# A change to a kernel

A Trainium2 kernel in Tile. Each change is traced through the code before it is run; then its result is given, and at the end why.

## The inputs

From the reference program:

~~~python
D_MODEL = 1024
BATCH = 1
SEQ = 256
DEPTH = 2
GRID_W = 64
CTX_LEN = 256
HEAD_DIM = 64
D_MIX = D_MODEL
D_RWKV = D_MIX // 2
D_CONV = D_MIX // 4
D_FOURIER = D_MIX - D_RWKV - D_CONV
N_RWKV_HEADS = D_RWKV // HEAD_DIM
N_CONV_GROUPS = D_CONV // HEAD_DIM
N_FOURIER_GROUPS = D_FOURIER // HEAD_DIM
D_DECAY_LORA = 64
D_AAA_LORA = 64
D_GATE_LORA = 128
D_FF = 2816
N_EXPERTS = 8
TOP_K = 2
D_FF_EXPERT = 3584
N_DENSE = (DEPTH + 1) // 2
N_MOE = DEPTH // 2
NORM_EPS = 1e-6
GN_EPS = 64e-5
POS_BASE = 10000.0
COL_SIZES = (D_RWKV, D_RWKV, D_DECAY_LORA, D_DECAY_LORA, D_AAA_LORA, D_AAA_LORA, D_RWKV, D_GATE_LORA,
             D_CONV, D_CONV, D_CONV, D_FOURIER)
D_STATE_COLS = 2 * D_RWKV + 2 * D_DECAY_LORA + 2 * D_AAA_LORA
D_IN = 4 * D_RWKV // 2 * 1 + D_RWKV + 2 * D_DECAY_LORA + 2 * D_AAA_LORA + D_GATE_LORA + 3 * D_CONV + D_FOURIER
kernel_name = "hybrid_rwkv7_shortconv_fourier_moe_dit"
_first_inputs = setup_inputs
_narrow_inputs = setup_inputs
~~~

The reference program's inputs, by name, type and shape:

~~~text
x: float32 [1, 256, 1024]
c: float32 [1, 1024]
ctx: float32 [1, 256, 1024]
c_ctx: float32 [1024]
ada_w: float32 [2, 1024, 6144]
ada_b: float32 [2, 6144]
norm_g: float32 [2, 4, 1024]
w_in: float32 [2, 1024, 2944]
w_out: float32 [2, 1024, 1024]
rwkv_mu: float32 [2, 2, 3, 512]
rwkv_mu_w: float32 [2, 2, 64]
rwkv_mu_a: float32 [2, 2, 64]
rwkv_w0: float32 [2, 2, 512]
rwkv_w2: float32 [2, 2, 64, 512]
rwkv_a0: float32 [2, 2, 512]
rwkv_a2: float32 [2, 2, 64, 512]
rwkv_g2: float32 [2, 128, 512]
rwkv_k_k: float32 [2, 512]
rwkv_k_a: float32 [2, 512]
rwkv_r_k: float32 [2, 8, 64]
rwkv_gn_w: float32 [2, 512]
rwkv_gn_b: float32 [2, 512]
conv_w: float32 [2, 3, 256]
ffn_w_gate: float32 [1, 1024, 2816]
ffn_w_up: float32 [1, 1024, 2816]
ffn_w_down: float32 [1, 2816, 1024]
router_w: float32 [1, 1024, 8]
router_b: float32 [1, 8]
moe_w_gate: float32 [1, 8, 1024, 3584]
moe_w_up: float32 [1, 8, 1024, 3584]
moe_w_down: float32 [1, 8, 3584, 1024]
~~~

## The kernel

This version passes the check below. Parts that the changes do not touch are left out, as marked.

~~~python
import math
from contextlib import ExitStack
import numpy as np
import concourse.bass as bass
import concourse.tile as tile
from concourse import mybir
F32 = mybir.dt.float32
F32R = mybir.dt.float32r
I32 = mybir.dt.int32
AF = mybir.ActivationFunctionType
OP = mybir.AluOpType
AX = mybir.AxisListType
PSUM = bass.MemoryType.PSUM
D = 1024
S = 256
NH = 8
HD = 64
DIN = 2944
DFF = 2816
NE = 8
DFE = 3584
EPS = 1e-6
GN_EPS = 64e-5
KAPPA = math.exp(-0.5)
CAPS = [192, 160, 128, 96, 64, 64, 32, 32]
# ... lines 26 to 52 left out
    def ax(n):
        an = (np.arange(n, dtype=f)[:, None] * omega[None]).astype(f).astype(np.float64)
        return np.concatenate([np.sin(an), np.cos(an)], -1).astype(f)
# ... lines 56 to 66 left out
class K:
    def __init__(self, nc, tc, A, out, dbg=None, stop=None):
        self.nc, self.tc, self.A, self.out = nc, tc, A, out
        self.dbg = dbg or {}
        self.stop = stop
        self.n = 0
        self.mc = {}
    def nm(self, s):
        self.n += 1
        return f"{s}_{self.n}"
    def pool(self, name, side="left", bufs=1):
        return self.tc.tile_pool(name=name, bufs=bufs, side=side, reuse_waits="tile")
    def ps(self, name="ps", tag="ch"):
        return self.psum.tile([128, 512], F32, name=self.nm(name), tag=tag, bufs={"ps": 1, "ch": 1, "sc": 2, "iv": 2, "fl": 2}[tag])
    def T(self, pool, shape, tag, dt=F32, bufs=None):
        return pool.tile(shape, dt, name=self.nm(tag), tag=tag, bufs=bufs)
    def split(self, hi, lo, src, eng=None):
        self.nc.scalar.activation(hi, src, AF.Copy)
        (eng or self.nc.vector).tensor_tensor(lo, src, hi.bitcast(F32), op=OP.subtract)
    def mm3(self, ps, lh, ll, rh, rl, first, last):
        mm = self.nc.tensor.matmul
        mm(ps, lhsT=lh, rhs=rh, start=first, stop=False)
        mm(ps, lhsT=lh, rhs=rl, start=False, stop=False)
        mm(ps, lhsT=ll, rhs=rh, start=False, stop=last)
    def mm(self, ps, l, r, start=True, stop=True):
        self.nc.tensor.matmul(ps, lhsT=l, rhs=r, start=start, stop=stop)
    def tr(self, ps, src, n=128):
        self.nc.tensor.transpose(ps, src, self.ident[0:n, 0:n])
    def dump(self, name, ap):
        if name in self.dbg:
            self.nc.sync.dma_start(self.dbg[name], ap)
    def go(self):
        with ExitStack() as st:
            self.st = st
            self.const = st.enter_context(self.pool("const"))
            self.dram = st.enter_context(self.tc.tile_pool(name="dram", bufs=1, space=bass.MemoryType.DRAM))
            self.psp = ExitStack()
            self.psum = self.psp.enter_context(self.tc.tile_pool(name="psum", bufs=4, space=PSUM, reuse_waits="tile"))
            self.start()
            self.trunk()
    def chk(self, name):
        return self.stop == name
    def start(self):
        nc, A = self.nc, self.A
        c = {}
        for name, shape in (("ident", [128, 128]), ("mask", [128, 128]), ("cent", [128, 128]), ("half", [128, 32]), ("rest", [128, 2]), ("reset", [128, 512])):
            t = self.const.tile(shape, mybir.dt.bfloat16 if name == "reset" else F32, name="k_" + name)
# ... lines 114 to 121 left out
        self.ada = self.const.tile([128, 8, 32], F32, name="ada")
# ... lines 123 to 133 left out
    def params(self, l):
        nc, A = self.nc, self.A
        pr = self.const.tile([68, 128], F32, name=f"pr{l}", tag="pr")
# ... lines 137 to 151 left out
        P = self.const.tile([128, 68], F32, name=f"P{l}", tag="P")
        nc.vector.tensor_copy(P, p[:, 0:68])
        Q = self.const.tile([128, 68], F32, name=f"Q{l}", tag="Q")
        nc.vector.tensor_scalar(Q, P, -1.0, 1.0, op0=OP.mult, op1=OP.add)
        R = self.const.tile([128, 68], F32, name=f"R{l}", tag="R")
        nc.vector.tensor_scalar(R, P, 2.0, None, op0=OP.mult)
        H = self.const.tile([128, 68], F32, name=f"H{l}", tag="H")
        nc.vector.tensor_scalar(H, P, 0.5, None, op0=OP.mult)
        G = self.const.tile([128, 68], F32, name=f"G{l}", tag="G")
# ... lines 161 to 163 left out
        self.w2 = lp.tile([128, 512], F32, name=f"w2_{l}", tag="w2")
        d(self.w2, A["rwkv_w2"][l].rearrange("d r c -> (d r) c"))
        self.a2 = lp.tile([128, 512], F32, name=f"a2_{l}", tag="a2")
# ... lines 167 to 172 left out
        self.rones = lp.tile([128, 4, 128], F32, name=f"rones{l}", tag="rones")
        self.ksum = lp.tile([128, 4, 32], F32, name=f"ksum{l}", tag="ksum")
# ... lines 175 to 178 left out
        for i, name in enumerate(("rwkv_k_k", "rwkv_gn_w")):
# ... lines 180 to 183 left out
            w = lp.tile([128, 512], F32R, name=f"hb{l}{i}", tag=f"hb{i}")
            self.stack(w, u, t, 1)
            self.hb.append(w)
    def stack(self, out, hi, x, i):
        self.nc.scalar.activation(hi, x, AF.Copy)
        self.nc.vector.scalar_tensor_tensor(out, hi.bitcast(F32), self.c["rest"][:, i:i + 1], x, op0=OP.mult, op1=OP.add)
# ... lines 190 to 194 left out
        def rows(tag, fill, one):
            t = self.T(pool, [128, 512], tag, bufs=None if keep else 2)
            eng.memset(t, fill)
            for s in range(2):
                one(t, s)
            return t
        def bias():
            t = rows("br" if keep else "u", 0.0, lambda t, s: load(t[s::32], A["ada_b"][l, 2048 * g:2048 * g + 2048].rearrange("(j n) -> j n", n=512)))
            if g != 1:
                h = slice(64, 128) if g == 0 else slice(0, 64)
                eng.tensor_scalar(t[h], t[h], 1.0, 0.0, op0=OP.add, op1=OP.add)
            return t
        def weight(t, s):
            for i, j in (((0, 2),), ((1, 0),), ((2, 0), (3, 2)))[g]:
                load(t[32 * j + s:32 * j + s + 33:32], A["norm_g"][l, i].rearrange("(j n) -> j n", n=512))
# ... lines 210 to 227 left out
    def mod_cols(self, name, ar, j0, tag="ch"):
        nc = self.nc
        t = self.const.tile([128, 2, 4, 2], F32, name=self.nm(name), tag=name)
        p = self.ps("mc", tag)
        for m in range(4):
            self.tr(p[:, 128 * m:128 * m + 128], ar[:, 128 * m:128 * m + 128])
        v = p.rearrange("p (m j r) -> p j m r", m=4, r=32)
        nc.vector.tensor_copy(t, v[:, j0:j0 + 2, :, 0:2])
        return t.rearrange("p h m s -> p (h m) s")
    def row(self, t, l, g, j, s):
        self.nc.sync.dma_start(t, self.ard[l, g][32 * j + s:32 * j + s + 1].to_broadcast([128, 512]))
        return t
    def rstd(self, pool, ss, n, eps, tag):
        nc = self.nc
        t = self.T(pool, list(ss.shape), tag)
        nc.vector.tensor_scalar(t, ss, 1.0 / n, eps, op0=OP.mult, op1=OP.add)
        nc.scalar.activation(t, t, AF.Sqrt)
        nc.vector.reciprocal(t, t)
        return t
    def rms(self, pool, x):
        ss = self.T(pool, [128, len(x)], "ss")
        for i, t in enumerate(x):
            junk = self.T(pool, [128, D], "junk")
            self.nc.scalar.activation(junk, t, AF.Square, accum_out=ss[:, i:i + 1])
        return self.rstd(pool, ss, D, EPS, "rs")
# ... lines 253 to 290 left out
    def trunk(self):
        nc, A = self.nc, self.A
        dt = lambda n, shape: self.dram.tile(shape, F32, name=n)
# ... lines 294 to 302 left out
        self.acc = {}
# ... lines 304 to 328 left out
        def fill(l, s, h, ms):
            for m in ms:
                self.in_proj(l, s, self.fp, *h, (m,), 4, ("fl",), 3, 2)
                next(side, None)
        def ada(*gs, tags=("hi", "lo")):
            for q in gs:
                yield from self.adaln(*q, self.fp, tags=tags)
        todo = (self.xd[1][0] if "xb0" in self.dbg else None)
# ... lines 337 to 456 left out
    def router(self, sc, sh, R):
        nc, V, A = self.nc, self.nc.vector, self.A
        t = self.const.tile([128, 80], F32, name="router")
# ... lines 460 to 474 left out
    def halves(self, x, R):
        nc = self.nc
        ss = self.T(self.const, [128, 2, 2], "hss", bufs=2)
        for h in range(2):
            for t in range(2):
                nc.scalar.activation(R["wl"]([128, 512]), x(t, h), AF.Square, accum_out=ss[:, h, t:t + 1])
        nc.vector.tensor_tensor(ss[:, 0], ss[:, 0], ss[:, 1], op=OP.add)
        return self.rstd(self.const, ss[:, 0], D, EPS, "hrs")
    def squares(self, x, R):
        ss = self.T(self.fp, [128, 2], "oss", bufs=2)
        for t in range(2):
            self.nc.scalar.activation(R["w"]([128, D]), x[t], AF.Square, accum_out=ss[:, t:t + 1])
        return self.rstd(self.fp, ss, D, EPS, "ors")
    def residual(self, s, y, x, gate, R):
        nc = self.nc
        r = self.squares(y, R)
        l, g, j0 = gate
        for h in range(2):
            ns = slice(512 * h, 512 * h + 512)
            p = self.row(R["u"]([128, 512]), l, g, j0 + h, s)
            for t in range(2):
                nc.vector.scalar_tensor_tensor(y[t][:, ns], y[t][:, ns], r[:, t:t + 1], p, op0=OP.mult, op1=OP.mult)
                nc.vector.tensor_tensor(x[t][:, ns], x[t][:, ns], y[t][:, ns], op=OP.add)
# ... lines 498 to 527 left out
    def cols(self, l, g, j0, tag="fl"):
        n = f"mc{l}{g}{j0}"
        if n not in self.mc:
            ar = self.T(self.fp, [128, 512], "u", bufs=2)
            self.nc.sync.dma_start(ar, self.ard[l, g])
            self.mc[n] = self.mod_cols(n, ar, j0, tag)
        return self.mc[n]
    def modulate(self, h, hi, lo, x, sc, sh):
        nc = self.nc
        nc.scalar.activation(hi, x, AF.Identity, scale=sc, bias=sh)
        nc.vector.tensor_scalar(h, x, sc, sh, op0=OP.mult, op1=OP.add)
        nc.vector.tensor_tensor(lo, h, hi.bitcast(F32), op=OP.subtract)
    def dumpx(self, name):
        if name in self.dbg:
            for s in range(2):
                self.nc.sync.dma_start(self.dbg[name][:, 2 * s:2 * s + 2], self.xd[int(name[1] == "b")][s])
# ... lines 544 to 562 left out
    def mix(self, l, s):
        nc, A, zd, yd, pool = self.nc, self.A, self.zds[l], self.yds[l], self.fp
        V, GP, P = nc.vector, nc.gpsimd, self.P
# ... lines 566 to 608 left out
        nc.scalar.activation(g, g, AF.Tanh, scale=0.5)
        GP.tensor_scalar(g, g, 0.5, 0.5, op0=OP.mult, op1=OP.add)
        nc.gpsimd.dma_start(yd[:, s, 4], g)
    def rwkv_start(self):
        self.todo = [(l, s, g, (l, s) != (1, 0)) for l in range(2) for s in range(2) for g in range(2)]
        self.pr, self.at = {}, {}
        self.wide, self.nt = False, 0
# ... lines 616 to 628 left out
    def bank(self, i):
        return ("ps", self.pb)[i]
    def tmp(self, a=4, dt=F32):
        self.nt = (self.nt + 1) % 8
        shape = [128, a, 512 // a]
        if self.wide and self.nt in (2, 5):
            return self.T(self.fp, shape, {2: "ah", 5: "y"}[self.nt], dt)
        return self.T(self.pre, shape, "t", dt, 5)
    def region(self, g, d):
        return slice(128 * g, 128 * g + 128) if d == 0 else slice(128 * (1 - g), 128 * (1 - g) + 128)
    def rd(self, ap, d):
        return ap if d == 0 else ap[..., ::-1]
    def window(self, s, g, d, m, n, tag, pt=slice(0, 128), bufs=2):
        t0 = self.region(g, d).start
        w = self.T(self.pre, [128, n, 130], tag, bufs=bufs)
        self.nc.sync.dma_start(w[pt], self.zd[m:m + n, pt, s, t0:t0 + 130].rearrange("m p n -> p m n"))
        return w
    def lerp(self, out, w, i, d, pt=slice(0, 128)):
        tmp = self.T(self.pre, [128, 128], "ltmp", bufs=2)
        self.nc.scalar.activation(tmp[pt], w[pt, 1:129], AF.Copy, scale=self.Q[pt, i:i + 1])
        self.nc.vector.scalar_tensor_tensor(self.rd(out, d), w[pt, 2 * d:2 * d + 128], self.P[pt, i:i + 1], tmp[pt],
                                            op0=OP.mult, op1=OP.add)
# ... lines 651 to 684 left out
    def prelim(self, s, g, d, want):
        nc, pre = self.nc, self.pre
        P, H, G = self.P, self.H, self.G
        V, GP = nc.vector, nc.gpsimd
# ... lines 689 to 707 left out
        V.tensor_scalar(sg, sg, 0.5, 0.5, op0=OP.mult, op1=OP.add)
# ... lines 709 to 715 left out
        nc.scalar.activation(di, cum, AF.Exp, scale=KAPPA)
# ... lines 717 to 727 left out
        V.scalar_tensor_tensor(t1, v8(ag), 1.0, di, op0=OP.add, op1=OP.mult)
# ... lines 729 to 757 left out
    def scores(self, i):
        nc, rw = self.nc, self.rw
        prep, n = self.pr[i], 128 if self.todo[i][3] else 64
        AT = self.T(rw, [128, 2, 2, 2, 4, 128], "AT", bufs=2)
# ... lines 762 to 775 left out
        self.at[i] = AT
    def scan(self, i):
# ... lines 778 to 780 left out
        V = nc.vector
        Y = self.T(rw, [128, 2, 4, 128], "Y") if want else None
# ... lines 783 to 787 left out
                p_ = self.ps("V", "sc")
# ... lines 789 to 856 left out
    def readout(self, l, s, g, Y):
        nc, pre = self.nc, self.pre
        V = nc.vector
# ... lines 860 to 874 left out
    def inverse(self, AT):
        nc, rw = self.nc, self.rw
        V = nc.vector
        NU = 32
# ... lines 879 to 898 left out
        W = self.T(rw, [64, NU, 32], "T32")
# ... lines 900 to 916 left out
    def out_proj(self, l, s, big=False, alt=False, wide=None):
# ... lines 918 to 924 left out
        y = []
        def units(ns, tags, k2s, ps):
            for k2 in k2s:
                for n in ns:
# ... lines 929 to 931 left out
                    for i in range(2):
                        k = (4 + 2 * k2 + i) % 8
                        wh, wl = R["wh"]([128, 512], F32R), R["wl"]([128, 512], F32R)
                        self.split(wh, wl, w[:, i])
                        for t in range(2):
                            if (n, t) not in ps:
                                ps[n, t] = self.ps("o", tags[n])
                            self.mm3(ps[n, t], hi[:, k, 128 * t:128 * t + 128], lo[:, k, 128 * t:128 * t + 128], wh, wl, k == 4, k == 3)
            if 3 in k2s:
                if not y:
                    y.extend(self.outputs(int(big)))
                for n, t in ps:
                    nc.scalar.activation(y[t][:, 512 * n:512 * n + 512], ps[n, t], AF.Copy)
        def gate():
            g2 = R["wh"]([128, 512])
            nc.sync.dma_start(g2, A["rwkv_g2"][l])
            sg = R["u"]([128, 256])
            nc.sync.dma_start(sg, self.yds[l][:, s, 4])
            acc = self.acc[s]
            for p2 in range(2):
                p = self.ps("gate", "ps" if wide else R["ps"])
# ... lines 953 to 955 left out
                for i in range(2):
                    q = 2 * p2 + i
                    nc.vector.scalar_tensor_tensor(acc[:, q], acc[:, q], self.R[:, 56 + q:57 + q], p[:, 256 * i:256 * i + 256], op0=OP.add, op1=OP.mult)
                ks = slice(2 * p2, 2 * p2 + 2)
                self.split(hi[:, ks], lo[:, ks], acc[:, ks])
        if l == 1:
            ps = {}
            units((0, 1), wide, (0, 1), ps)
            AT = self.T(self.rw, [128, 4, 2, 512], "AT", F32R, 2)
# ... lines 965 to 967 left out
            for k2 in range(2):
                for n in range(2):
                    w = R["w"]([128, 2, 512])
                    nc.sync.dma_start(w, A["w_out"][l, 256 * k2:256 * k2 + 256, 512 * n:512 * n + 512].rearrange("(k p) n -> p k n", p=128))
                    wh, wl = room.pop(), room.pop()
                    self.split(wh, wl, w)
                    parts.append((k2, n, wh, wl))
            gate()
            for k2, n, wh, wl in parts:
                for i in range(2):
                    k = 2 * k2 + i
                    for t in range(2):
                        self.mm3(ps[n, t], hi[:, k, 128 * t:128 * t + 128], lo[:, k, 128 * t:128 * t + 128], wh[:, i], wl[:, i], False, k == 3)
            return [[ps[n, t] for n in range(2)] for t in range(2)]
        elif wide:
# ... lines 983 to 991 left out
    def room(self, alt):
        fp, pre = self.fp, self.pre
        at = lambda pool, tag, bufs: (lambda shape, dt=F32: self.T(pool, shape, tag, dt, bufs))
        if alt:
            return dict(w=at(pre, "ar", 4), wh=at(pre, "bk", 4), wl=at(pre, "bk", 4), u=at(pre, "win", 2), h=at(self.rw, "R2", 2), ps="iv")
        return dict(w=at(fp, "wf", 3), wh=at(fp, "wh", 2), wl=at(fp, "wl", 2), u=at(fp, "u", 2), h=at(fp, "h", 2), ps="fl")
    def outputs(self, s):
        return [self.T(p, [128, D], n) for p, n in (((self.yp, "acc0"), (self.fp, "y")), ((self.yp, "acc1"), (self.rw, "Y")))[s]]
    def whole(self, big):
        if big:
            return self.T(self.rw, [128, 2, 8, 256], "AT", F32, 2)[:, 0], None
        return self.T(self.fp, [128, 8, 256], "hi"), None
    def parts(self, big):
        if big:
            t = self.T(self.rw, [128, 2, 8, 256], "AT", F32R, 2)
            return t[:, 0], t[:, 1]
        return [self.T(self.fp, [128, 8, 256], n, F32R) for n in ("hi", "lo")]
    def ffn(self, parts, groups, both=None):
        nc, A, fp = self.nc, self.A, self.fp
        R = self.room(both is not None)
        gu, dn = (("fl", "iv"), (("sc", "sc"), ("ps", "ch"))) if both is not None else (("fl",), (("fl", "fl"),))
        for g, (f0, nf) in enumerate(groups):
            hid = [[self.T(fp, [128, 4, 256], n, F32R) for n in ("ah", "al")]]
            if both is not None:
                b = both[:, :, g % 2]
                hid.append([b[:, 0], b[:, 1]])
            for i in range(nf):
                f = f0 + i
                ps = [self.ps("gu", t) for t in gu]
                for u, name in enumerate(("ffn_w_gate", "ffn_w_up")):
                    w = self.T(fp, [128, 8, 128], "wf", bufs=3)
                    nc.sync.dma_start(w, A[name][0, :, 128 * f:128 * f + 128].rearrange("(k p) n -> p k n", p=128))
                    for k0 in (0, 4):
                        wh = R["wh"]([128, 4, 128], F32R)
                        wl = R["wl"]([128, 4, 128], F32R)
                        self.split(wh, wl, w[:, k0:k0 + 4])
                        for p, (hi, lo, y) in zip(ps, parts):
                            for k in range(4):
                                self.mm3(p[:, 256 * u:256 * u + 256], wh[:, k], wl[:, k], hi[:, k0 + k], lo[:, k0 + k], k0 + k == 0, k0 + k == 7)
                for p, (ah, al) in zip(ps, hid):
                    a = self.T(fp, [128, 256], "h", bufs=2)
                    nc.scalar.activation(a, p[:, 0:256], AF.Silu)
                    nc.vector.tensor_tensor(a, a, p[:, 256:512], op=OP.mult)
                    self.split(ah[:, i], al[:, i], a)
                yield
            for n in range(2):
                ns = slice(512 * n, 512 * n + 512)
                ps = [[self.ps("dn", t) for t in ts_] for ts_ in dn]
                for f2 in range(0, nf, 2):
                    r0 = 128 * (f0 + f2)
                    w = self.T(fp, [128, 2, 512], "wf", bufs=3)
                    nc.sync.dma_start(w, A["ffn_w_down"][0, r0:r0 + 256, ns].rearrange("(k p) n -> p k n", p=128))
                    for i in range(2):
                        wh, wl = R["wh"]([128, 512], F32R), R["wl"]([128, 512], F32R)
                        self.split(wh, wl, w[:, i])
                        for pt, (ah, al) in zip(ps, hid):
                            for t in range(2):
                                ts_ = slice(128 * t, 128 * t + 128)
                                self.mm3(pt[t], ah[:, f2 + i, ts_], al[:, f2 + i, ts_], wh, wl, f2 + i == 0, f2 + i == nf - 1)
                for pt, (hi, lo, y) in zip(ps, parts):
                    for t in range(2):
                        if id(y[t]) + n not in self.begun:
                            self.begun.add(id(y[t]) + n)
                            nc.scalar.activation(y[t][:, ns], pt[t], AF.Copy)
                        else:
                            nc.vector.tensor_tensor(y[t][:, ns], y[t][:, ns], pt[t], op=OP.add)
                yield
    def ranks(self, pool, src, n, lt):
        V = self.nc.vector
# ... lines 1061 to 1064 left out
        V.tensor_tensor(gt, a, b, op=OP.is_gt)
        V.tensor_tensor(eq, a, b, op=OP.is_equal)
        l = lt.rearrange("p (n a b) -> p n a b", n=1, a=8)
        V.tensor_tensor(eq, eq, l.to_broadcast([128, n, 8, 8]), op=OP.mult)
        V.tensor_tensor(gt, gt, eq, op=OP.add)
        r = self.T(pool, [128, n, 8], "rank")
        V.tensor_reduce(r, gt, axis=AX.X, op=OP.add)
        return r
    def moe(self, l, x, r, rt, xp, mp):
        nc, A = self.nc, self.A
        V, T = nc.vector, self.T
# ... lines 1076 to 1085 left out
        hd = self.dram.tile([128, 2, D], F32, name="hd")
        ex = Experts(self, mp, pq, gq, ei, en, mc[:, 72:328], hd)
        with self.pool("route", "right") as rp:
# ... lines 1089 to 1095 left out
            for k2 in range(4):
# ... lines 1097 to 1101 left out
                if k2 % 2:
                    nc.scalar.activation(dst, p, AF.Copy)
                else:
                    V.tensor_copy(dst, p)
# ... lines 1106 to 1112 left out
            for t in range(2):
                V.scalar_tensor_tensor(hf[:, t], x[:, t], r[:, t:t + 1], sc, op0=OP.mult, op1=OP.mult)
                nc.gpsimd.tensor_tensor(hf[:, t], hf[:, t], sh, op=OP.add)
                nc.scalar.activation(h2[:, 0, t], hf[:, t], AF.Copy)
                nc.gpsimd.tensor_tensor(h2[:, 1, t], hf[:, t], h2[:, 0, t].bitcast(F32), op=OP.subtract)
            rank = self.ranks(rp, lg, 2, mc[:, 0:64])
            sel = T(rp, [128, 2, 8], "sel")
# ... lines 1120 to 1125 left out
            rc = self.ranks(rp, cnt, 1, mc[:, 0:64])
            oh = T(rp, [128, 1, 8, 8], "oh")
            io = mc[:, 64:72]
            V.tensor_tensor(oh[:, 0], rc.to_broadcast([128, 8, 8]), io.unsqueeze(2).to_broadcast([128, 8, 8]), op=OP.is_equal)
            def sort(src, dst, n):
                tm = T(rp, [128, n, 8, 8], "tm")
                V.tensor_tensor(tm, oh.to_broadcast([128, n, 8, 8]), src.unsqueeze(2).to_broadcast([128, n, 8, 8]), op=OP.mult)
                V.tensor_reduce(dst, tm, axis=AX.X, op=OP.add)
            ef = T(rp, [128, 1, 8], "ef")
# ... lines 1135 to 1146 left out
            xs = T(rp, [128, 2, 8], "ex")
            V.tensor_tensor(xs, lg, m1.unsqueeze(2).to_broadcast([128, 2, 8]), op=OP.subtract)
            nc.scalar.activation(xs, xs, AF.Exp)
            V.tensor_tensor(xs, xs, sel, op=OP.mult)
# ... lines 1151 to 1158 left out
            ov = T(rp, [128, 8], "ov")
            V.tensor_tensor(ov, ef[:, 0, 0:8], mc[:, 328:336], op=OP.is_gt)
            V.tensor_reduce(ef[:, 0, 8:9], ov, axis=AX.X, op=OP.add)
            V.tensor_copy(en, ef[:, 0])
            nc.gpsimd.dma_start(hd, hf)
            tags = ("sc", "iv", "fl")
            ex.start(rp, [h2[:, i] for i in range(2)], lambda i: self.ps("he", tags[i % 3]))
        self.psp.close()
        xp.close()
        if self.stop == "mo0":
            return
        with self.tc.tile_pool(name="psm", bufs=1, space=PSUM, reuse_waits="tile") as pp, self.pool("exp") as ep:
            ex.go(ep, pp)
        self.psum = pp
class Experts:
    TILES = [[(0, 0), (0, 32), (0, 64), (0, 96)], [(1, 0), (1, 32), (1, 64), (1, 96)], [(0, 128), (0, 160), (1, 128), (7, 0)],
             [(2, 0), (2, 32), (2, 64), (2, 96)], [(4, 0), (4, 32), (5, 0), (5, 32)], [(3, 0), (3, 32), (3, 64), (6, 0)]]
    ROUNDS = [(0, 1, 2), (3, 4, 5)]
    ORDER = [(r, c) for c in range(4) for r in (0, 1)]
    MORE = [[(0, 192), (0, 224)], [(1, 160), (1, 192), (1, 224)]] + [[(q, CAPS[q] + 32 * i) for i in range(n)] for q, n in
                                                                   ((2, 2), (3, 1), (4, 2), (5, 1), (6, 2), (7, 1))]
    def __init__(self, k, mp, pq, gq, ei, en, iota, hd):
        self.k, self.mp = k, mp
        self.nc, self.A = k.nc, k.A
        self.pq, self.gq, self.ei, self.en, self.iota, self.hd = pq, gq, ei, en, iota, hd
    def T(self, shape, tag, dt=F32, bufs=1):
        return self.k.T(self.ep, shape, tag, dt, bufs)
    def ps(self, tag):
        return self.pp.tile([128, 512], F32, name=self.k.nm(tag), tag=tag, bufs={"tr": 2, "gu": 6}[tag])
    def select(self, pool, tiles):
        n = sum(32 * len(t) for t in tiles)
        P = self.k.T(pool, [128, 2, n], "P", F32R)
        for t in range(2):
            c = 0
            for quads in tiles:
                i = 0
                while i < len(quads):
                    q, s0 = quads[i]
                    m = 32
                    while i + m // 32 < len(quads) and quads[i + m // 32] == (q, s0 + m):
                        m += 32
                    self.nc.vector.tensor_scalar(P[:, t, c:c + m], self.iota[:, s0:s0 + m], self.pq[:, t, q:q + 1], None, op0=OP.is_equal)
# ... lines 1201 to 1204 left out
    def whole(quads):
        return len(quads) == 4 and len({q for q, s0 in quads}) == 1
    def gather(self, pool, tiles, h2, ps, he, parts=None):
        nc, k, V = self.nc, self.k, self.nc.vector
        n = sum(32 * len(t) for t in tiles)
        nw = 128 * sum(map(self.whole, tiles))
        P = self.select(pool, tiles)
        mm = lambda p, part, kk, t, c0, c1, start, stop: nc.tensor.matmul(p[:, c0:c1], lhsT=h2[part][:, t, 128 * kk:128 * kk + 128], rhs=P[:, t, c0:c1],
                                                                          start=start, stop=stop, skip_group_check=True)
        for kk in range(8):
            p = ps(2 * kk)
            for t in range(2):
                mm(p, 0, kk, t, 0, n, t == 0, False)
            for t in range(2):
                mm(p, 1, kk, t, nw, n, False, t == 1)
            if nw:
                pl = ps(2 * kk + 1)
                for t in range(2):
                    mm(pl, 1, kk, t, 0, nw, t == 0, t == 1)
                nc.scalar.activation(parts[0][:, kk], p[:, 0:nw], AF.Copy)
                nc.vector.tensor_copy(parts[1][:, kk], pl[:, 0:nw])
            if kk % 2:
                V.tensor_copy(he[:, kk], p[:, nw:n])
            else:
                nc.scalar.activation(he[:, kk], p[:, nw:n], AF.Copy)
        out, c = [], 0
        for i, quads in enumerate(tiles):
            m = 32 * len(quads)
            Pd = P[:, :, c:c + m].bitcast(F32)
            p = ps(i)
            for t in range(2):
                k.tr(p[0:m, 128 * t:128 * t + 128], Pd[:, t])
            for j, (q, s0) in enumerate(quads):
                js = slice(32 * j, 32 * j + 32)
                for t in range(2):
                    k.mm(p[js, 256:257], Pd[:, t, js], self.gq[:, t, q:q + 1], t == 0, t == 1)
            pt = k.T(self.mp, [128, 256], "PT", F32R, 6)
            V.tensor_copy(pt[0:m], p[0:m, 0:256])
            g = k.T(self.mp, [128, 1], "gs", bufs=6)
            V.tensor_copy(g[0:m], p[0:m, 256:257])
            rows = [x[:, :, c:c + m] for x in parts] if self.whole(quads) else [he[:, :, c - nw:c - nw + m]]
            out.append(dict(quads=quads, m=m, he=rows, PT=pt[0:m], g=g[0:m]))
            c += m
        return out
    def start(self, pool, h2, ps):
        T = self.k.T
        self.y = T(self.mp, [128, 2, D], "ymoe")
        self.nc.gpsimd.memset(self.y, 0.0)
        self.tiles = []
        for i in range(2):
            tiles = self.TILES[3 * i:3 * i + 3]
            n = sum(map(self.whole, tiles))
            he = T(self.mp, [128, 8, 384 - 128 * n], f"he{i}")
            parts = [T(self.mp, [128, 8, 128 * n], f"he{i}{j}", F32R) for j in range(2)]
            self.tiles += self.gather(pool, tiles, h2, ps, he, parts)
    def go(self, ep, pp):
        nc, k = self.nc, self.k
        self.ep, self.pp = ep, pp
        self.ev, self.acc = {}, {}
        rounds = [[self.tiles[i] for i in r] for r in self.ROUNDS]
        with k.tc.manual_schedule(engines={mybir.EngineType.PE}):
            for r, c in self.ORDER:
                self.step(rounds[r], c)
        self.end()
        with k.tc.If(nc.values_load(self.en[0:1, 8:9], min_val=0, max_val=8) > 0):
            for quads in self.MORE:
                q, s0 = quads[0]
                cnt = nc.values_load(self.en[0:1, q:q + 1], min_val=0, max_val=S)
                with k.tc.If(cnt > s0):
                    hh = self.T([128, 2, D], "wf", bufs=self.NW)
                    nc.sync.dma_start(hh, self.hd)
                    h2 = [self.T([128, 2, D], "wf", F32R, self.NW) for part in range(2)]
                    k.split(*h2, hh)
                    he = self.T([128, 2048], "wf", bufs=self.NW)[:, 0:1024].rearrange("p (k n) -> p k n", k=8)
                    self.ev = {}
                    tiles = self.gather(ep, [quads], h2, lambda i: self.ps("tr"), he[:, :, 0:32 * len(quads)])
                    for c in range(4):
                        self.step(tiles, c)
            self.end()
    NW = 8
    def expert(self, q):
        if q not in self.ev:
            self.ev[q] = self.nc.sync.value_load(self.ei[0:1, q:q + 1], min_val=0, max_val=NE - 1)
        return self.ev[q]
    def up_weights(self, name, q, c, i):
        w = self.T([128, 2048], "wf", bufs=self.NW)
        v = w[:, 0:1792].rearrange("p (k n) -> p k n", k=2)
        src = self.A[name][0][bass.ds(self.expert(q), 1), 256 * i:256 * i + 256, 896 * c:896 * c + 896][0]
        self.nc.sync.dma_start(v, src.rearrange("(k p) n -> p k n", p=128))
        return [v[:, 0], v[:, 1]]
    def down_weights(self, q, c, u):
        n = min(4, 14 - 4 * u)
        w = self.T([128, 2048], "wf", bufs=self.NW)
        src = self.A["moe_w_down"][0][bass.ds(self.expert(q), 1), 896 * c:896 * c + 896, :][0].rearrange("(p j) n -> p (j n)", j=7)
        self.nc.sync.dma_start(w[:, 0:512 * n], src[:, 2048 * u:2048 * u + 512 * n])
        return [w[:, 512 * i:512 * i + 1024] for i in range(0, n, 2)]
    def parts(self, w, n):
        hi, lo = [self.T([128, 1024], t, F32R, 3)[:, 0:n] for t in ("wh", "wl")]
        self.k.split(hi, lo, w)
        return hi, lo
    def products(self, p, cols, tile, lhs, rhs, first, last):
        mm, quads = self.k.mm, tile["quads"]
        if self.whole(quads):
            for l, r in ((0, 0), (1, 0), (0, 1)):
                for i, ps in enumerate(p):
                    mm(ps[:, 0:cols], lhs[l], rhs[r][:, cols * i:cols * i + cols], first and l == r, last and r == 1)
            return
        for i, ps in enumerate(p):
            for j, (q, s0) in enumerate(quads):
                js = slice(32 * j, 32 * j + 32)
                mm(ps[js, 0:cols], lhs[0][:, js], rhs[q][:, cols * i:cols * i + cols], first, last)
    def step(self, tiles, c):
        nc, V = self.nc, self.nc.vector
        experts = list(dict.fromkeys(q for t in tiles for q, s0 in t["quads"]))
        banks = lambda: [[self.ps("gu") for s in range(2)] for t in tiles]
        a = [self.T([128, 896], "a", bufs=3) for t in tiles]
        turn = lambda t, w, j, n: self.parts(w[t["quads"][0][0]][j], n) if self.whole(t["quads"]) else {q: w[q][j] for q in w}
        for up in range(2):
            ps = banks()
            for i in range(4):
                w = {q: self.up_weights("moe_w_up" if up else "moe_w_gate", q, c, i) for q in experts}
                for t, p in zip(tiles, ps):
                    for kk in range(2):
                        self.products(p, 448, t, [x[:, 2 * i + kk] for x in t["he"]], turn(t, w, kk, 896), i + kk == 0, i + kk == 4)
            for t, p, o in zip(tiles, ps, a):
                m = t["m"]
                for s in range(2):
                    o_ = o[0:m, 448 * s:448 * s + 448]
                    if up:
                        V.tensor_tensor(o_, o_, p[s][0:m, 0:448], op=OP.mult)
                    else:
                        nc.scalar.activation(o_, p[s][0:m, 0:448], AF.Silu)
        aT = [self.trans(t, o) for t, o in zip(tiles, a)]
        ps = banks()
        for u in range(4):
            w = {q: self.down_weights(q, c, u) for q in experts}
            for t, p, o in zip(tiles, ps, aT):
                for j in range(2 * u, min(2 * u + 2, 7)):
                    self.products(p, 512, t, [x[:, j] for x in o], turn(t, w, j - 2 * u, 1024), j == 0, j == 6)
        for t, p in zip(tiles, ps):
            m, key = t["m"], id(t)
            if c == 0:
                self.acc[key] = self.T([128, D], "acc", bufs=6)
            for n in range(2):
                o = self.acc[key][0:m, 512 * n:512 * n + 512]
                if c == 0:
                    nc.scalar.activation(o, p[n][0:m], AF.Copy)
                else:
                    V.tensor_tensor(o, o, p[n][0:m], op=OP.add)
            if c == 3:
                self.back(t, self.acc[key][0:m])
    def trans(self, t, a):
        nc, k, m = self.nc, self.k, t["m"]
        whole = self.whole(t["quads"])
        o = [self.T([128, 7, 128], n, F32R, 2) for n in ("aTh", "aTl")] if whole else [self.T([128, 7, 128], "aT", bufs=2)]
        for j0 in (0, 4):
            n = min(4, 7 - j0)
            p = self.ps("tr")
            for j in range(n):
                k.tr(p[:, m * j:m * j + m], a[0:m, j0 + j::7], m)
            src = p[:, 0:m * n].rearrange("p (j m) -> p j m", m=m)
            if whole:
                k.split(o[0][:, j0:j0 + n, 0:m], o[1][:, j0:j0 + n, 0:m], src)
            else:
                nc.scalar.activation(o[0][:, j0:j0 + n, 0:m], src, AF.Copy)
        return [x[:, :, 0:m] for x in o]
    def back(self, t, acc):
        nc, V, m = self.nc, self.nc.vector, t["m"]
        for n in range(2):
            ns = slice(512 * n, 512 * n + 512)
            oh, ol = [self.T([128, 1024], x, F32R, 3)[:, 0:512] for x in ("wh", "wl")]
            nc.scalar.activation(oh[0:m], acc[:, ns], AF.Copy, scale=t["g"])
            V.scalar_tensor_tensor(ol[0:m], acc[:, ns], t["g"], oh[0:m].bitcast(F32), op0=OP.mult, op1=OP.subtract)
            for h in range(2):
                p = self.ps("tr")
                hs = slice(128 * h, 128 * h + 128)
                self.k.mm(p, t["PT"][:, hs], oh[0:m], True, False)
                self.k.mm(p, t["PT"][:, hs], ol[0:m], False, True)
                V.tensor_tensor(self.y[:, h, ns], self.y[:, h, ns], p, op=OP.add)
    def end(self):
        nc, V, k, y = self.nc, self.nc.vector, self.k, self.y
        x = self.T([128, 2048], "wf", bufs=self.NW).rearrange("p (t n) -> p t n", t=2)
        nc.sync.dma_start(x, k.x0)
        gate = self.T([128, 2048], "wf", bufs=self.NW)[:, 0:1024].rearrange("p (t n) -> p t n", t=2)
        for h in range(2):
            k.row(gate[:, h], 1, 2, 2 + h, 1)
        ss = self.T([128, 2, 2], "oss")
        for h in range(2):
            for t in range(2):
                junk = self.T([128, 2048], "wf", bufs=self.NW)[:, 0:512]
                nc.scalar.activation(junk, y[:, t, 512 * h:512 * h + 512], AF.Square, accum_out=ss[:, h, t:t + 1])
            if h == 0:
                nc.scalar.activation(self.T([128, 2], "early"), ss[:, 0], AF.Sqrt)
        V.tensor_tensor(ss[:, 0], ss[:, 0], ss[:, 1], op=OP.add)
        r = k.rstd(self.ep, ss[:, 0], D, EPS, "ors")
        for h in range(2):
            ns = slice(512 * h, 512 * h + 512)
            for t in range(2):
                d = self.T([128, 1024], ("wh", "wl")[t], bufs=3)[:, 0:512]
                V.scalar_tensor_tensor(d, y[:, t, ns], r[:, t:t + 1], gate[:, h], op0=OP.mult, op1=OP.mult)
                (nc.gpsimd if t else V).tensor_tensor(x[:, t, ns], x[:, t, ns], d, op=OP.add)
                nc.sync.dma_start(k.out[0, 128 * t:128 * t + 128, ns], x[:, t, ns])
_INS = ["x", "c", "ctx", "c_ctx", "ada_w", "ada_b", "norm_g", "w_in", "w_out", "rwkv_mu", "rwkv_mu_w", "rwkv_mu_a",
        "rwkv_w0", "rwkv_w2", "rwkv_a0", "rwkv_a2", "rwkv_g2", "rwkv_k_k", "rwkv_k_a", "rwkv_r_k", "rwkv_gn_w",
        "rwkv_gn_b", "conv_w", "ffn_w_gate", "ffn_w_up", "ffn_w_down", "router_w", "router_b", "moe_w_gate",
        "moe_w_up", "moe_w_down"]
def kernel(**inputs):
    import concourse.bacc as bacc
    from concourse.bass_utils import run_bass_kernel_spmd
    nc = bacc.Bacc("TRN2", target_bir_lowering=False, num_devices=1)
    arrays = {n: np.ascontiguousarray(inputs[n]) for n in _INS}
    arrays.update(constants())
    arrays = {"in_" + n: a for n, a in arrays.items()}
    A = {n[3:]: nc.dram_tensor(n, a.shape, mybir.dt.from_np(a.dtype), kind="ExternalInput").ap() for n, a in arrays.items()}
    out = nc.dram_tensor("out", (1, S, D), F32, kind="ExternalOutput").ap()
    with tile.TileContext(nc, schedule_with_timeline_sim=True) as tc:
        K(nc, tc, A, out).go()
    return run_bass_kernel_spmd(nc, [arrays], core_ids=[0]).results[0]["out"]
~~~

## The check

Each version is built for the chip and then run in the instruction-level simulator with its race detector on. The run must end, and the outputs must be finite and agree with the reference within bounds. A version can fail by a data race, a semaphore race, a deadlock, NaN or inf, wrong values, a read of memory that it has not written, or a refusal by the build. The simulator fills memory that was never written with NaN and refuses most reads of bytes that still belong to an earlier tile. Tile gives a tile its slot at its first write; tiles of one tag take their slots in the order in which the code first writes them, while other ready work may be reordered; a deadlock over slots is found when the kernel is built.

## Change 1, to the kernel above

~~~diff
--- before.py
+++ after.py
@@ -1171,9 +1171,9 @@
             ex.go(ep, pp)
         self.psum = pp
 class Experts:
-    TILES = [[(0, 0), (0, 32), (0, 64), (0, 96)], [(1, 0), (1, 32), (1, 64), (1, 96)], [(0, 128), (0, 160), (1, 128), (7, 0)],
-             [(2, 0), (2, 32), (2, 64), (2, 96)], [(4, 0), (4, 32), (5, 0), (5, 32)], [(3, 0), (3, 32), (3, 64), (6, 0)]]
-    ROUNDS = [(0, 1, 2), (3, 4, 5)]
+    TILES = [[(0, 0), (0, 32), (0, 64), (0, 96)], [(2, 0), (2, 32), (2, 64), (2, 96)], [(0, 128), (0, 160), (6, 0), (7, 0)],
+             [(1, 0), (1, 32), (1, 64), (1, 96)], [(1, 128), (3, 0), (3, 32), (3, 64)], [(4, 0), (4, 32), (5, 0), (5, 32)]]
+    ROUNDS = [(0, 2, 1), (4, 3, 5)]
     ORDER = [(r, c) for c in range(4) for r in (0, 1)]
     MORE = [[(0, 192), (0, 224)], [(1, 160), (1, 192), (1, 224)]] + [[(q, CAPS[q] + 32 * i) for i in range(n)] for q, n in
                                                                    ((2, 2), (3, 1), (4, 2), (5, 1), (6, 2), (7, 1))]
@@ -1260,11 +1260,12 @@
     def go(self, ep, pp):
         nc, k = self.nc, self.k
         self.ep, self.pp = ep, pp
-        self.ev, self.acc = {}, {}
+        self.ev, self.acc, self.todo = {}, {}, []
         rounds = [[self.tiles[i] for i in r] for r in self.ROUNDS]
         with k.tc.manual_schedule(engines={mybir.EngineType.PE}):
             for r, c in self.ORDER:
                 self.step(rounds[r], c)
+            self.flush()
         self.end()
         with k.tc.If(nc.values_load(self.en[0:1, 8:9], min_val=0, max_val=8) > 0):
             for quads in self.MORE:
@@ -1280,6 +1281,7 @@
                     tiles = self.gather(ep, [quads], h2, lambda i: self.ps("tr"), he[:, :, 0:32 * len(quads)])
                     for c in range(4):
                         self.step(tiles, c)
+                    self.flush()
             self.end()
     NW = 8
     def expert(self, q):
@@ -1319,40 +1321,53 @@
         banks = lambda: [[self.ps("gu") for s in range(2)] for t in tiles]
         a = [self.T([128, 896], "a", bufs=3) for t in tiles]
         turn = lambda t, w, j, n: self.parts(w[t["quads"][0][0]][j], n) if self.whole(t["quads"]) else {q: w[q][j] for q in w}
+        aT = {}
         for up in range(2):
             ps = banks()
             for i in range(4):
                 w = {q: self.up_weights("moe_w_up" if up else "moe_w_gate", q, c, i) for q in experts}
-                for t, p in zip(tiles, ps):
+                for n, (t, p, o) in enumerate(zip(tiles, ps, a)):
+                    late = len(self.todo)
                     for kk in range(2):
                         self.products(p, 448, t, [x[:, 2 * i + kk] for x in t["he"]], turn(t, w, kk, 896), i + kk == 0, i + kk == 4)
-            for t, p, o in zip(tiles, ps, a):
-                m = t["m"]
-                for s in range(2):
-                    o_ = o[0:m, 448 * s:448 * s + 448]
-                    if up:
-                        V.tensor_tensor(o_, o_, p[s][0:m, 0:448], op=OP.mult)
-                    else:
-                        nc.scalar.activation(o_, p[s][0:m, 0:448], AF.Silu)
-        aT = [self.trans(t, o) for t, o in zip(tiles, a)]
+                    self.flush(late)
+                    if i == 3:
+                        m = t["m"]
+                        for s in range(2):
+                            o_ = o[0:m, 448 * s:448 * s + 448]
+                            if up:
+                                V.tensor_tensor(o_, o_, p[s][0:m, 0:448], op=OP.mult)
+                            else:
+                                nc.scalar.activation(o_, p[s][0:m, 0:448], AF.Silu)
+                        if up:
+                            self.todo.append(lambda n=n, t=t, o=o: aT.update({n: self.trans(t, o)}))
         ps = banks()
         for u in range(4):
             w = {q: self.down_weights(q, c, u) for q in experts}
-            for t, p, o in zip(tiles, ps, aT):
+            for n, (t, p) in enumerate(zip(tiles, ps)):
+                if n not in aT:
+                    self.flush()
+                late = len(self.todo)
                 for j in range(2 * u, min(2 * u + 2, 7)):
-                    self.products(p, 512, t, [x[:, j] for x in o], turn(t, w, j - 2 * u, 1024), j == 0, j == 6)
-        for t, p in zip(tiles, ps):
-            m, key = t["m"], id(t)
-            if c == 0:
-                self.acc[key] = self.T([128, D], "acc", bufs=6)
-            for n in range(2):
-                o = self.acc[key][0:m, 512 * n:512 * n + 512]
-                if c == 0:
-                    nc.scalar.activation(o, p[n][0:m], AF.Copy)
-                else:
-                    V.tensor_tensor(o, o, p[n][0:m], op=OP.add)
-            if c == 3:
-                self.back(t, self.acc[key][0:m])
+                    self.products(p, 512, t, [x[:, j] for x in aT[n]], turn(t, w, j - 2 * u, 1024), j == 0, j == 6)
+                self.flush(late)
+                if u == 3:
+                    m, key = t["m"], id(t)
+                    if c == 0:
+                        self.acc[key] = self.T([128, D], "acc", bufs=6)
+                    for h in range(2):
+                        o = self.acc[key][0:m, 512 * h:512 * h + 512]
+                        if c == 0:
+                            nc.scalar.activation(o, p[h][0:m], AF.Copy)
+                        else:
+                            V.tensor_tensor(o, o, p[h][0:m], op=OP.add)
+                    if c == 3:
+                        self.todo += self.back(t, self.acc[key][0:m])
+    def flush(self, n=None):
+        n = len(self.todo) if n is None else n
+        now, self.todo = self.todo[:n], self.todo[n:]
+        for f in now:
+            f()
     def trans(self, t, a):
         nc, k, m = self.nc, self.k, t["m"]
         whole = self.whole(t["quads"])
@@ -1370,17 +1385,22 @@
         return [x[:, :, 0:m] for x in o]
     def back(self, t, acc):
         nc, V, m = self.nc, self.nc.vector, t["m"]
-        for n in range(2):
+        def products(n, oh, ol):
             ns = slice(512 * n, 512 * n + 512)
-            oh, ol = [self.T([128, 1024], x, F32R, 3)[:, 0:512] for x in ("wh", "wl")]
-            nc.scalar.activation(oh[0:m], acc[:, ns], AF.Copy, scale=t["g"])
-            V.scalar_tensor_tensor(ol[0:m], acc[:, ns], t["g"], oh[0:m].bitcast(F32), op0=OP.mult, op1=OP.subtract)
             for h in range(2):
                 p = self.ps("tr")
                 hs = slice(128 * h, 128 * h + 128)
                 self.k.mm(p, t["PT"][:, hs], oh[0:m], True, False)
                 self.k.mm(p, t["PT"][:, hs], ol[0:m], False, True)
                 V.tensor_tensor(self.y[:, h, ns], self.y[:, h, ns], p, op=OP.add)
+        out = []
+        for n in range(2):
+            ns = slice(512 * n, 512 * n + 512)
+            oh, ol = [self.T([128, 1024], x, F32R, 3)[:, 0:512] for x in ("wh", "wl")]
+            nc.scalar.activation(oh[0:m], acc[:, ns], AF.Copy, scale=t["g"])
+            V.scalar_tensor_tensor(ol[0:m], acc[:, ns], t["g"], oh[0:m].bitcast(F32), op0=OP.mult, op1=OP.subtract)
+            out.append(lambda n=n, oh=oh, ol=ol: products(n, oh, ol))
+        return out
     def end(self):
         nc, V, k, y = self.nc, self.nc.vector, self.k, self.y
         x = self.T([128, 2048], "wf", bufs=self.NW).rearrange("p (t n) -> p t n", t=2)
~~~

### Trace

1. Hunks in order.
 - `TILES` and `ROUNDS`: new contents and order of the six tiles. This touches `he0`, `he1`, `parts`, and the set of experts per round.
 - `go`: adds the list `self.todo`, a `flush()` after the `ORDER` loop inside the manual PE schedule, and one after each overflow tile.
 - `step`: evacuates each tile's `gu` banks right after its last product. `trans` and the products of `back` become closures, run behind a later tile's matmuls. Tags: `gu` (6), `tr` (2), `a` (3), `aTh`/`aTl`/`aT` (2), `acc` (6), `wh`/`wl` (3).
 - `flush`: runs the first n closures.
 - `back`: scales `oh`, `ol` at once and returns two closures holding the matmuls and the add into `self.y`.

2. Does `TILES` still cover each expert up to `CAPS = [192, 160, 128, 96, 64, 64, 32, 32]`?
 - Rank 0: 0..96, then 128 and 160, so 192. Rank 1: tile 3 plus (1,128), so 160. Rank 2: tile 1, 128.
 - Rank 3: 0, 32, 64, so 96. Ranks 4 and 5: 64 each. Ranks 6 and 7: 32 each.
 - That is 24 quads with no duplicate, and `MORE` starts exactly at each cap. No token is lost or doubled.

3. Does `gather` still find the whole tiles first? It relies on `nw = 128 * sum(map(self.whole, tiles))` and on `c - nw`.
 - First three tiles: whole, whole, mixed. nw = 256, n = 384. `x[:, :, c:c + m]` takes c = 0 and 128; the mixed tile takes `he[:, :, 0:128]`. `he0` is 384 − 256 = 128 wide.
 - Last three: whole, mixed, mixed. nw = 128; the mixed slices are 0:128 and 128:256 of a 256-wide `he1`.
 - `select` joins (0,128),(0,160) into 64 columns and (3,0..64) into 96; iota is 256 wide. Every column of `P` is written, and all index ranges stay inside.

4. Rounds. `(0, 2, 1)` is whole, mixed, whole, with experts 0, 6, 7, 2. `(4, 3, 5)` is mixed, whole, mixed, with experts 1, 3, 4, 5. Each weight group therefore takes four `wf` slots of `NW = 8`. The next group of four can load while the current one is read, and a third waits only for matmuls of the first, which stand earlier on PE. No circular wait arises there.

5. Is `aT[n]` always filled before use? In a three-tile step at up = 1, i = 3:
 - n = 0: `late` = 0, products, nothing flushed, trans 0 appended.
 - n = 1: `late` = 1, products, trans 0 runs, trans 1 appended.
 - n = 2: trans 1 runs, trans 2 appended.
 - Down u = 0, n = 0: 0 is in `aT`, `late` = 1, products, trans 2 runs. At n = 1 and n = 2 the keys exist.
 - A one-tile overflow step reaches u = 0 with key 0 absent, and `if n not in aT: self.flush()` fills it.
 The lambda binds `n=n, t=t, o=o`, so late evaluation picks the right tile. `aT` is local to the step, and its closure runs within that step.

6. Could the deferred `trans` read `a` after reuse, or exceed `aT` slots? Trans 2 runs in u = 0 of its own step; the next write of tag `a` is the next step's Silu. Round 0 uses two `aTh` and one `aT`; round 1 one `aTh` and two `aT`. Each tag's slots suffice for a step, and the preceding step's readers are its down products, already earlier on PE. Ordering against those readers comes from Tile's tile tracking.

7. `gu`: six banks per `banks()`. At up = 1, tile 0's first matmul needs a bank that the Silu evacuates. At i = 3 that Silu depends on tile 0's finished products. The down banks likewise follow the two multiplications per tile. No evacuation depends on a later PE instruction. The reads cover columns 0:448 or 0:512, all written by the quads or the whole matmul (m = 128 for all six). The mixed quads start groups in separate 32-partition quadrants; the Trainium skill's PSUM page says groups in different quadrants of one bank are independent.

8. The sharpest question: `wh`/`wl` have three slots, and `back` holds two of each while PE is fixed in program order. If a following whole tile called `parts` twice before the flush, its second matmul would wait for a slot whose reader stands later on PE. Run c = 3, round 0, u = 3:
 - Tile 0: one `parts` (j = 6), call it p1; `back` takes o0, o1.
 - Tile 2, mixed: no `parts`; flush(2) emits the readers of o0, o1. Its `back` takes o2 (after p1) and o3 (after o0), both with earlier readers.
 - Tile 1, whole: `range(6, 7)` gives one `parts`, p2, over o1, already read. Products, then flush(2) reads o2, o3. `back` takes o4, o5.
 - Next step (1,3), up = 0, i = 0 begins with tile 4, mixed: no `parts` calls, so both kk trips need no slot; flush(2) then reads o4, o5. Tile 3 follows with two `parts` freely.

9. Round 1, u = 3:
 - Tile 4, mixed: `back` takes b0, b1.
 - Tile 3: one `parts` in the third slot, products, flush(2) reads b0, b1; `back` takes c0 (after that `parts`) and c1 (after b0).
 - Tile 5, mixed: flush reads c0, c1; `back` takes d0, d1.
 - `self.flush()` closes them inside the PE schedule.
 The order in `ROUNDS` is what keeps a whole tile from opening round 1. At c < 3 no `back` closure exists, and a pending trans holds no `wh` slot.

10. `tr`: two banks; trans uses two, `products` four in turn. Each is evacuated by ScalarE or VectorE work that depends only on preceding PE work. The two matmuls per bank form one uninterrupted group.

11. Overflow: `self.flush()` stands inside `tc.If(cnt > s0)`, so no closure escapes the block. `self.todo` is empty on entry because the main loop's flush ran. Each tile's acc key is written at c = 0 before it is read. `end()` reads `y` after every add has been issued, and Tile orders the reads.

12. Arithmetic: `back` applies the same scale and subtraction per output half and the same two matmuls per `tr` bank; `h` in the evacuation replaces the old `n` without shadowing the tile index. Only the order of fp32 additions into `y` changes. No new operand shape, engine or dtype appears, and no pool tag grows.

13. Weighing: the riskiest new access is the held `oh`/`ol` pair against three `wh` slots. It is closed by `ROUNDS = [(0, 2, 1), (4, 3, 5)]` with `self.flush(late)`, since every tile after a `back` calls `parts` at most once before the flush. No fault was found; the forecast is that the check passes, with a slot deadlock as the residual risk.

Verdict before the run: it passes the check (chance of passing: 88 in 100).

### Result

The version passed the check. It also gave the right result on a Trainium2 chip.

## Why change 1 passed

A near version deadlocked:

~~~text
DeadlockException: Deadlock detected!
Tile wh_4142_22282 (needed by I-22284, InstActivation from kernel.py::1399) is waiting for a slot of tag 'wh' of pool 'exp' (bufs=3); all of that tag's slots are held by wh_4027_21410, wh_4029_21414, wh_4140_22278.
If the tiles on a line above must be live at the same time, raise bufs= for their tag or give some of them another tag.
  line 1439, in kernel: with tile.TileContext(nc, schedule_with_timeline_sim=True) as tc:
~~~

From that version to this one:

~~~diff
--- before.py
+++ after.py
@@ -1282,4 +1282,5 @@
                     for c in range(4):
                         self.step(tiles, c)
+                    self.flush()
             self.end()
     NW = 8
~~~

The easiest place to break was the overflow loop. `self.todo += self.back(t, self.acc[key][0:m])` leaves two closures per tile, each holding an `oh` and an `ol` not yet read by PE. The added `self.flush()` after the `c` loop stands inside `tc.If(cnt > s0)`, so each tile's matmuls and adds into `self.y` are issued in the block that wrote their inputs.

The near version lacks only that line. Its message names `wh_4027`, `wh_4029` and `wh_4140` as holders, with `wh_4142` waiting in a ScalarE activation. From one overflow tile's first `oh` to the next tile's, the code makes 4 names in `back`, 4 `tr` banks in the late closures, 16 in `hh` through `gather` and 89 in four steps: 113, which is 4140 − 4027. So the pairs come from consecutive overflow tiles, likely the first two.

The count also shows that the late readers had been issued, by `self.flush(late)` in the next tile's block. The slots stayed held, likely because those tiles were written in one `If` and read in another; the message does not state that rule. Two held plus two new exceed `bufs=3`.

In the main loop a later tile's flush falls in the same schedule, with no `If` between.

The trace in hindsight. Step 11 decided it: "no closure escapes the block" is what the near version violates, though the step did not follow a leftover pair into the next tile's slots. Steps 8 and 9 recount the main-loop `wh` slots correctly, and the pass settles that no deadlock arises there. Step 8's warning about two `parts` calls need not follow: with two slots held, the second call could take the third slot again, whose readers stand earlier on PE. Step 4 is false in "waits only for matmuls of the first": whole tiles read `wf` through `self.k.split(hi, lo, w)` on ScalarE and VectorE; only mixed tiles' matmuls read it directly. Its absence of a cycle still held in the build. Step 3's "Every column of `P` is written" rests partly on the left-out end of `select`, which the change does not touch.

To carry over. When matmuls are deferred into closures that hold pool tiles, check that every closure is flushed inside the same `tc.If` block that wrote its tiles, and count the tag's slots with the pending pair included.
